# A change to a kernel

A Trainium2 kernel in Tile. Each change is traced through the code before it is run; then its result is given, and at the end why.

## The inputs

From the reference program:

~~~python
D_MODEL = 1024
BATCH = 1
SEQ = 1024
DEPTH = 1
PLE_DIM = 256
BRANCH_WIDTH = D_MODEL // 2
N_BRANCH = 3
FOX_HEAD_DIM = 64
FOX_HEADS = BRANCH_WIDTH // FOX_HEAD_DIM
FOX_WIDTH = FOX_HEADS * FOX_HEAD_DIM
FOX_BLOCK = 128
SC_WIDTH = BRANCH_WIDTH
SC_KERNEL = 3
DN_HEAD_DIM = 128
DN_HEADS = BRANCH_WIDTH // DN_HEAD_DIM
DN_WIDTH = DN_HEADS * DN_HEAD_DIM
DN_CONV = 4
DN_CHUNK = 64
D_FF = 128 * ((8 * D_MODEL // 3 + 127) // 128)
FFN_CONV = 3
EPS = 1e-6
IN_SIZES = (3 * FOX_WIDTH, FOX_HEADS, 3 * SC_WIDTH, 3 * DN_WIDTH, DN_HEADS, DN_HEADS, DN_WIDTH, N_BRANCH * D_MODEL)
IN_WIDTH = sum(IN_SIZES)
kernel_name = 'hybrid_fox_shortconv_gdn_parallel_block'
~~~

The reference program's inputs, by name, type and shape:

~~~text
x: float32 [1, 1024, 1024]
p: float32 [1, 1, 1024, 256]
g_mix: float32 [1, 1024]
w_in: float32 [1, 1024, 8208]
b_fox_f: float32 [1, 8]
fox_q_gain: float32 [1, 64]
fox_k_gain: float32 [1, 64]
sc_conv_w: float32 [1, 3, 512]
dn_conv_w: float32 [1, 4, 1536]
dn_a_log: float32 [1, 4]
dn_dt_bias: float32 [1, 4]
dn_norm_gain: float32 [1, 128]
w_branch: float32 [1, 3, 512, 1024]
w_o: float32 [1, 1024, 1024]
g_ffn: float32 [1, 1024]
w_up: float32 [1, 1024, 5632]
ffn_conv_w: float32 [1, 3, 5632]
w_down: float32 [1, 2816, 1024]
g_ple: float32 [1, 1024]
w_ple_gate: float32 [1, 1024, 1024]
w_ple: float32 [1, 256, 1024]
~~~

## The kernel

This version passes the check below. Parts that the changes do not touch are left out, as marked.

~~~python
from contextlib import ExitStack, contextmanager, nullcontext
import concourse.bass as bass
import concourse.tile as tile
from concourse import mybir
from concourse._compat import with_exitstack
F32 = mybir.dt.float32
F32R = mybir.dt.float32r
AF = mybir.ActivationFunctionType
ALU = mybir.AluOpType
AX = mybir.AxisListType
P = 128
T = 1024
D = 1024
KT = D // P
NF = 22
EPS = 1e-6
BIG = 1e30
LOG2E = 1.4426950408889634
LN2_HI, LN2_LO = 0.693145751953125, 1.4286068203094172e-6
ROUND = 1.5 * 2**23
KEPT = (2, 3)
GROUPS = [KEPT, (0, 1, 4, 5), (6, 8, 10, 7, 9, 11), (12, 13, 14, 15), (16, 18, 20, 17, 19, 21)]
TC_ARGS = dict(schedule_with_timeline_sim=True)
LAG, NDVE, WPOOL = 5, 1, 1
WR, WO, SUMS, SUBS = 2, 5, "gvgv", "vvvvvvg"
PLAIN = 2
MM, PQ, SM1, SM2 = 2, 2, 2, 4
PLAN = {"start": "krr", "tail": "rr", "ahead": "r", "recursion": "rrrrrrrr", "solve": "rrrr",
# ... lines 29 to 37 left out
NB = (slice(0, 512), slice(512, 1024))
C_G1, C_G2, C_G3, C_QG, C_KG, C_SC, C_DN, C_NG, C_FF = 0, 8, 16, 24, 25, 26, 38, 86, 87
NCOL = C_FF + 132
U_FQ, U_FK, U_FV, U_SB, U_SC, U_SV, U_DN, U_Z, U_GT = 0, 4, 8, 12, 16, 20, 24, 36, 40
@with_exitstack
def hybrid_block(ctx: ExitStack, tc: tile.TileContext, I, out, dbg=None):
    nc = tc.nc
    dbg = dbg or {}
    V, S, G, Q = nc.vector, nc.scalar, nc.gpsimd, nc.sync
    uid = [0]
    def nm(s):
        uid[0] += 1
        return f"{s}_{uid[0]}"
    cp = ctx.enter_context(tc.tile_pool(name="cp", bufs=1))
    wp = ctx.enter_context(tc.tile_pool(name="wp", bufs=2))
    xp = ctx.enter_context(tc.tile_pool(name="xp", bufs=16))
    dr = ctx.enter_context(tc.tile_pool(name="dr", bufs=1, space=bass.MemoryType.DRAM))
    scopes, homes = [], {}
    @contextmanager
    def phase(name, psum=None, **roles):
        with ExitStack() as es:
            def pool(n, **k):
                return es.enter_context(tc.tile_pool(name=n, bufs=1, reuse_waits="tile", **k))
            sb = pool(name)
            ps = pool(name + "p", space=bass.MemoryType.PSUM) if psum else None
            old = dict(homes)
            homes.update({r: (sb, n) for r, n in roles.items()})
            homes.update({r: (ps, n) for r, n in (psum or {}).items()})
            scopes.append(sb)
            yield
            scopes.pop()
            homes.clear()
            homes.update(old)
    def pt(tag, bufs, w=512, dt=F32):
        pool, n = homes.setdefault(tag, (scopes[-1], bufs))
        return pool.tile([P, w], dt, tag=tag, name=nm(tag), bufs=n)
    def bank(role):
        pool, n = homes[role]
        return pool.tile([P, 512], F32, tag=role, name=nm(role), bufs=n)
    def mmb():
        return bank("mm")
    def smb():
        return bank("sm")
    def evb():
        return bank("ev")
    def tmp(role="tmp", dt=F32, w=512):
        return pt(role if role in homes else "tmp", 0, 516, dt)[:, 0:w]
    def small(n):
        return cp.tile([P, 8], F32, tag="small", name=nm("small"), bufs=24)[:, 0:n]
    def const(shape, dt, name):
        return cp.tile(shape, dt, tag=name, name=name)
    S.preload_act_table_set("natural_log_exp_and_others")
    cst = const([P, 7, P], F32, "cst")
    cols = const([P, NCOL], F32, "cols")
    rows = const([P, 16], F32, "rows")
    S.dma_start(cols, I["cols"])
    ident, Uf, maskI, maskS, caus, bdf, off32 = (cst[:, i, :] for i in range(7))
    ones_r = const([P, P], F32R, "ones_r")
    def col(i):
        return cols[:, i : i + 1]
    pe = [None]
    def mm(o, l, r, start, stop, more=False):
        pe[0] = nc.tensor.matmul(o, lhsT=l, rhs=r, start=start, stop=stop, skip_group_check=more)
    def split(h, l, x, eng=None):
        S.activation(h, x, AF.Copy)
        (eng or V).tensor_tensor(out=l, in0=x, in1=h.bitcast(F32), op=ALU.subtract)
    weng = [G if WPOOL else V]
    def wraw(src, n=1024):
        wr = wp.tile([P, 1024], F32, tag="wr", name=nm("wr"), bufs=WR)
        Q.dma_start(wr[:, :n], src)
        return wr
    def wsplit(x, eng):
        m = x.shape[-1]
        w = wp.tile([P, 1024], F32R, tag="wo", name=nm("wo"), bufs=WO)
        h, l = w[:, 0:m], w[:, 512 : 512 + m]
        split(h, l, x, eng)
        return h, l
    def wload(src, n=1024, eng=None):
        wr = wraw(src, n)
        return [wsplit(wr[:, c : min(c + 512, n)], eng or weng[0]) for c in range(0, n, 512)]
    def step(ps, w, j, x, nb, first, last):
        h, l = x
        wh, wl = w[j // 4]
        sl = slice(j % 4 * P, j % 4 * P + P)
        mm(ps, wh[:, sl], h[:, NB[nb]], first, False)
        mm(ps, wh[:, sl], l[:, NB[nb]], False, False)
        mm(ps, wl[:, sl], h[:, NB[nb]], False, last)
    def dense(w, kts, mov, evac, koff=0):
        for nb in range(2):
            ps = mmb()
            for j in range(kts):
                step(ps, w, koff + j, mov[j], nb, j == 0, j == kts - 1)
            evac(nb, ps)
    def product(ps, w, xs, more=False):
        wh, wl = w
        for j, x in enumerate(xs):
            sl = slice(j * P, j * P + P)
            h, l = x[:, 0:512], x[:, 512:1024]
            mm(ps, wh[:, sl], h, j == 0 and not more, False, more)
            mm(ps, wh[:, sl], l, False, False, more)
            mm(ps, wl[:, sl], h, False, j == len(xs) - 1, more)
    def operand(x, new):
        o = new()
        split(o[:, 0:512], o[:, 512:1024], x)
        return o
    def moving_sums(b1, b2, new, eng):
        x11, x12, x21, x22 = b1[:, NB[0]], b1[:, NB[1]], b2[:, NB[0]], b2[:, NB[1]]
        t3, t2, t4 = (pt("u", 4) for _ in range(3))
        for e, o, x, y in zip(eng, (t3, x12, t2, t4), (x22, x12, x22, x21), (x12, x11, x12, t2)):
            (G if e == "g" else V).tensor_tensor(out=o, in0=x, in1=y, op=ALU.subtract)
        return {6: operand(t2, new), 5: operand(x12, new), 7: operand(t3, new), 4: operand(t4, new)}
    def wpair(src):
        w = pt("wq", 3, 1024)
        return w, Q.dma_start(w, src).ins
    def stationary(a, b, m):
        a11, a12, a21, a22 = a[:, 0:m], a[:, m : 2 * m], b[:, 0:m], b[:, m : 2 * m]
        s1, s2, s3, s4 = (pt("ws", 3)[:, 0:m] for _ in range(4))
        for e, o, x, y, op in zip(SUMS, (s1, s2, s3, s4), (a21, s1, a11, a12), (a22, a11, a21, s2), (ALU.add,) + (ALU.subtract,) * 3):
            (G if e == "g" else V).tensor_tensor(out=o, in0=x, in1=y, op=op)
        return {k: lambda x=x, e=e: wsplit(x, G if e == "g" else V)
                for k, x, e in zip((1, 4, 2, 6, 3, 7, 5), (a11, a22, a12, s2, s4, s3, s1), SUBS)}
    def seven(pairs, xs):
        old = None
        for new in [*pairs, None]:
            if new:
                w, ev, done = new()
                a, b, c = mmb(), mmb(), mmb()
                s1, u2, v = pt("u", 4), pt("u", 4), pt("u", 4)
                product(a, w[1](), xs[1])
                S.activation(s1, a, AF.Copy)
            if old:
                oa, ob, ou2, ow, oev, odone = old
                product(oa, ow[3](), xs[3], True)
                oev(0, 1, oa)
            if new:
                product(c, w[2](), xs[2])
                ev(0, 0, c, s1)
            if old:
                product(ob, ow[4](), xs[4], True)
                oev(1, 0, ob, ou2)
                odone()
            if new:
                product(a, w[6](), xs[6], True)
                S.activation(u2, a, AF.Copy)
                product(b, w[7](), xs[7])
                product(a, w[5](), xs[5], True)
                S.activation(v, a, AF.Copy)
                ev(1, 1, b, v)
                old = a, b, u2, w, ev, done
    def plain(ws, xs, outs):
        ps = [mmb() for _ in range(4)]
        for k in range(8):
            kt, half = k // 2, k % 2
            for m in range(2):
                wh, wl = ws[2 * m + half]
                sl = slice(kt * P, kt * P + P)
                for nb in range(2):
                    x = xs[half, nb][kt]
                    h, l, o = x[:, 0:512], x[:, 512:1024], ps[2 * m + nb]
                    mm(o, wh[:, sl], h, k == 0, False)
                    mm(o, wh[:, sl], l, False, False)
                    mm(o, wl[:, sl], h, False, k == 7)
        for o, p in zip(outs, ps):
            S.activation(o, p, AF.Copy)
    def rsqrt(ps, scale, neg=False, t=None):
        w = ps.shape[-1]
        y = tmp("y") if w == 512 else small(w)
        if t is None:
            t = tmp("t") if w == 512 else small(w)
        S.activation(t, ps, AF.Ln, scale=scale)
        S.activation(y, t, AF.Exp, scale=-0.5)
        S.activation(t, y, AF.Square)
        V.scalar_tensor_tensor(out=t, in0=t, scalar=(0.5 if neg else -0.5) * scale, in1=ps, op0=ALU.mult, op1=ALU.mult)
        return t, y
    def newton(o, t, y, neg=False):
        V.scalar_tensor_tensor(out=o, in0=t, scalar=-1.5 if neg else 1.5, in1=y, op0=ALU.add, op1=ALU.mult)
    def norm_operand(kt, x, c):
        h, l = (xp.tile([P, T], F32R, tag="xg", name=nm("xg")) for _ in range(2))
        for nb in range(2):
            S.activation(h[:, NB[nb]], x[:, NB[nb]], AF.Copy, scale=col(c + kt))
            V.scalar_tensor_tensor(out=l[:, NB[nb]], in0=x[:, NB[nb]], scalar=col(c + kt),
                                   in1=h.bitcast(F32)[:, NB[nb]], op0=ALU.mult, op1=ALU.subtract)
        return h, l
    def sumsq(acc, x, first, eng=(G, G)):
        for nb in range(2):
            sq = acc[nb] if first else tmp("sq")
            last = S.activation(sq, x[:, NB[nb]], AF.Square).ins
            if not first:
                eng[nb].tensor_tensor(out=acc[nb], in0=acc[nb], in1=sq, op=ALU.add)
        return last
    def make_rstd(acc, between=None):
        r = cp.tile([P, T], F32, tag="rs", name=nm("rs"))
        parts = []
        for nb in range(2):
            h, l = tmp("h", F32R), tmp("l", F32R)
            S.activation(h, acc[nb], AF.Copy)
            V.scalar_tensor_tensor(out=l, in0=acc[nb], scalar=D * EPS / P, in1=h.bitcast(F32),
                                   op0=ALU.add, op1=ALU.subtract)
            parts.append((h, l))
        after = between() if between else None
        for nb in range(2):
            h, l = parts[nb]
            ps = smb()
            with tc.issue_after(after) if after else nullcontext():
                mm(ps, ones_r, h, True, False)
                mm(ps, ones_r, l, False, True)
            newton(r[:, NB[nb]], *rsqrt(ps, 1.0 / D))
        return r
    ydr = [[dr.tile([P, T], F32, tag=f"y{b}{j}", name=f"y{b}{j}") for j in range(4)] for b in range(3)]
    ydn = dr.tile([P, 4, T], F32, tag="ydn", name="ydn")
    qdr = dr.tile([P, 4, T], F32, tag="qdr", name="qdr")
    kdr = dr.tile([P, 4, T], F32, tag="kdr", name="kdr")
    cdr = dr.tile([12, T], F32, tag="cdr", name="cdr")
    vdr = dr.tile([P, 4, T], F32, tag="vdr", name="vdr")
    x2dr, pdr = ([dr.tile([P, T], F32, tag=f"{n}{k}", name=f"{n}{k}") for k in range(8)] for n in ("x2d", "pd"))
    adr = [dr.tile([P, T], F32, tag=f"ad{f}", name=f"ad{f}") for f in range(NF)]
# ... lines 254 to 261 left out
    def first_norm():
# ... lines 263 to 269 left out
        V.tensor_tensor(out=pair[:, :, 1], in0=wsr.rearrange("p (k c) -> p k c", c=16),
                        in1=pair[:, :, 0].bitcast(F32), op=ALU.subtract)
        acc = [pt("acc", 2) for _ in range(2)]
        xr = [pt("xr", 8, T) for _ in range(KT)]
        few, pq, pr_ = ([bank(r) for _ in range(2)] for r in ("sm", "mm", "sm"))
        for kt in range(KT):
# ... lines 276 to 278 left out
            if kt == 0:
                wq = wload(I["win"][U_FQ], eng=V)
            if kt == 2:
                wr, _, _, evac = raw_tile(spare["r"].pop(0), V)
            if kt:
                sumsq(acc, xr[kt - 1], kt == 1, (V, V))
        sumsq(acc, xr[KT - 1], False, (V, V))
        for kt in range(KT):
            for nb in range(2):
# ... lines 288 to 294 left out
        for nb in range(2):
# ... lines 296 to 300 left out
        early[U_FQ] = pq
        rs = make_rstd(acc)
        w, _, _, evac = raw_tile(spare["r"].pop(0))
        for nb in range(2):
# ... lines 305 to 312 left out
        V.tensor_scalar(out=x, in0=x, scalar1=87.0, scalar2=-87.0, op0=ALU.min, op1=ALU.max)
        V.tensor_scalar(out=n, in0=x, scalar1=LOG2E, scalar2=ROUND, op0=ALU.mult, op1=ALU.add)
        V.tensor_scalar(out=n, in0=n, scalar1=-ROUND, scalar2=None, op0=ALU.add)
        V.tensor_scalar(out=k, in0=n, scalar1=127.0, scalar2=None, op0=ALU.add)
        V.tensor_scalar(out=k, in0=k, scalar1=23, scalar2=None, op0=ALU.logical_shift_left)
        V.scalar_tensor_tensor(out=r, in0=n, scalar=-LN2_HI, in1=x, op0=ALU.mult, op1=ALU.add)
        V.scalar_tensor_tensor(out=r, in0=n, scalar=-LN2_LO, in1=r, op0=ALU.mult, op1=ALU.add)
        V.tensor_scalar(out=x, in0=r, scalar1=1.0 / 5040, scalar2=None, op0=ALU.mult)
        for c in (720, 120, 24, 6, 2, 1):
            V.scalar_tensor_tensor(out=x, in0=x, scalar=1.0 / c, in1=r, op0=ALU.add, op1=ALU.mult)
        V.scalar_tensor_tensor(out=x, in0=x, scalar=1.0, in1=k.bitcast(F32), op0=ALU.add, op1=ALU.mult)
    def few_logits(few):
        sm32 = pt("sm32", 1, T)
        for nb, ps in enumerate(few):
            V.tensor_tensor(out=sm32[:32, NB[nb]], in0=ps[:32], in1=rs[:32, NB[nb]], op=ALU.mult)
        pst = smb()
        for t in range(8):
            nc.tensor.transpose(pst[:, t * 32 : t * 32 + 32], sm32[:32, t * P : t * P + P], ident[:32, :32])
        smt = pt("smt", 1, P).rearrange("p (t c) -> p t c", c=16)
        both = pst[:, 0:256].rearrange("p (t k c) -> p t k c", k=2, c=16)
        V.tensor_copy(smt, both[:, :, 0])
        V.tensor_tensor(out=smt, in0=smt, in1=both[:, :, 1], op=ALU.add)
        return smt
    def scalars(smt):
        def flat(tag):
            return pt(tag, 1, 100)
        def byc(t):
            return t[:, 0:96].rearrange("p (c t) -> p c t", t=8)
        def byt(t):
            return t[:, 0:96].rearrange("p (t c) -> p t c", c=12)
        y, ye = flat("Y"), flat("ye")
        Y, Ye = byt(y), byt(ye)
        V.scalar_tensor_tensor(out=Y[:, :, 0:8], in0=smt[:, :, 0:8], scalar=-1.0,
                               in1=rows[:, 0:8].unsqueeze(1).to_broadcast([P, 8, 8]),
                               op0=ALU.mult, op1=ALU.subtract)
        V.tensor_tensor(out=Y[:, :, 8:12], in0=smt[:, :, 12:16],
                        in1=rows[:, 8:12].unsqueeze(1).to_broadcast([P, 8, 4]), op=ALU.add)
        V.scalar_tensor_tensor(out=Ye, in0=Y, scalar=-1.0, in1=Y, op0=ALU.mult, op1=ALU.min)
# ... lines 351 to 354 left out
        V.tensor_scalar(out=z, in0=e, scalar1=2.0, scalar2=None, op0=ALU.add)
        V.reciprocal(z, z)
        V.scalar_tensor_tensor(out=z, in0=z, scalar=2.0, in1=e, op0=ALU.mult, op1=ALU.mult)
        V.scalar_tensor_tensor(out=q, in0=z, scalar=0.25, in1=z, op0=ALU.mult, op1=ALU.mult)
        V.tensor_scalar(out=a, in0=q, scalar1=1.0 / 17, scalar2=None, op0=ALU.mult)
        for c in (15, 13, 11, 9, 7, 5, 3):
            V.scalar_tensor_tensor(out=a, in0=a, scalar=1.0 / c, in1=q, op0=ALU.add, op1=ALU.mult)
        V.scalar_tensor_tensor(out=a, in0=a, scalar=1.0, in1=z, op0=ALU.add, op1=ALU.mult)
        V.scalar_tensor_tensor(out=y[:, 0:96], in0=y[:, 0:96], scalar=0.0, in1=a, op0=ALU.max, op1=ALU.add)
        lf = flat("er")
        V.tensor_scalar(out=byc(lf)[:, 0:8, :], in0=Y[:, :, 0:8].rearrange("p t c -> p c t"), scalar1=-1.0,
                        scalar2=None, op0=ALU.mult)
        V.scalar_tensor_tensor(out=byc(lf)[:, 8:12, :], in0=Y[:, :, 8:12].rearrange("p t c -> p c t"), scalar=-1.0,
                               in1=ye[:, 96:100].unsqueeze(2).to_broadcast([P, 4, 8]), op0=ALU.mult, op1=ALU.mult)
        lfh, lfl = (pt(n, 1, 96, F32R) for n in ("lfh", "lfl"))
        split(lfh, lfl, lf[:, 0:96])
        V.tensor_scalar(out=beta, in0=smt[:, :, 8:12].rearrange("p t c -> p c t"), scalar1=-80.0, scalar2=None,
                        op0=ALU.max)
        S.activation(beta, beta, AF.Exp, scale=-1.0)
        S.activation(beta, beta, AF.Ln, bias=1.0)
        S.activation(beta, beta, AF.Exp, scale=-1.0)
# ... lines 376 to 384 left out
        V.tensor_tensor(out=gall, in0=pg[:, 0:96].rearrange("p (c t) -> p c t", t=8), in1=cpre, op=ALU.add)
# ... lines 386 to 391 left out
        S.activation(eGt, tot[:, 8:12, :], AF.Exp)
        V.tensor_tensor(out=kdx, in0=tot[:, 8:12, :], in1=Gc, op=ALU.subtract)
        S.activation(kdx, kdx, AF.Exp)
        V.scalar_tensor_tensor(out=nbe, in0=eG, scalar=-1.0, in1=beta, op0=ALU.mult, op1=ALU.mult)
    def sq_sum(x, m, eps, q):
        h, l = tmp("h", F32R), tmp("l", F32R)
        S.activation(h, x, AF.Square)
        G.tensor_tensor(out=q, in0=x, in1=x, op=ALU.mult)
        V.scalar_tensor_tensor(out=l, in0=q, scalar=eps, in1=h.bitcast(F32), op0=ALU.add, op1=ALU.subtract)
        ps = evb()
        mm(ps, m, h, True, False)
        mm(ps, m, l, False, True)
        return ps
    def conv_in(nb, prev, k):
        cv = tmp("cv", w=516)
        if nb == 0:
            G.memset(cv[:, 0 : k - 1], 0.0)
        else:
            G.tensor_copy(cv[:, 0 : k - 1], prev[:, 512 : 512 + k - 1])
        return cv
    def conv_out(cv, c0, k):
        o = tmp("o")
        S.activation(o, cv[:, 0:512], AF.Copy, scale=col(c0))
        for i in range(1, k):
            V.scalar_tensor_tensor(out=o, in0=cv[:, i : i + 512], scalar=col(c0 + i), in1=o,
                                   op0=ALU.mult, op1=ALU.add)
        return o
    raw = {}
    def raw_tile(u, eng=None):
        raw[u] = dr.tile([P, T], F32, tag=f"r{u}", name=f"r{u}")
        def f(nb, ps):
            o = tmp("o")
            S.activation(o, ps, AF.Copy)
            Q.dma_start(raw[u][:, NB[nb]], o)
        return wload(I["win"][u], eng=eng), KT, xg, f
    def fox_proj(j):
        def st():
            return pt("st", 10, T, F32R)
        qs, kh, kl, vs = [], [], [], []
        def evac_qk(isq):
            def f(nb, ps):
# ... lines 433 to 440 left out
                def low(o, i, hi):
                    V.scalar_tensor_tensor(out=o, in0=u[i], scalar=g[i], in1=hi.bitcast(F32)[i, s],
                                           op0=ALU.mult, op1=ALU.subtract)
                for e in range(2):
                    a, b = slice(64 * e, 64 * e + 64), slice(64 - 64 * e, 128 - 64 * e)
# ... lines 446 to 454 left out
        def evac_v(nb, ps):
            u = tmp("o")
            V.tensor_tensor(out=u, in0=ps, in1=rs[:, NB[nb]], op=ALU.mult)
            pv = evb()
            for t in range(4):
                nc.tensor.transpose(pv[:, t * P : t * P + P], u[:, t * P : t * P + P], ident)
            p4 = pv.rearrange("p (t h c) -> p t h c", h=2, c=64)
            v4 = vs[nb].rearrange("p t (b c) -> p t b c", c=64)
            S.activation(v4[:, :, 0:4:3, :], p4, AF.Copy)
            V.tensor_tensor(out=v4[:, :, 1:3, :], in0=p4, in1=v4.bitcast(F32)[:, :, 0:4:3, :], op=ALU.subtract)
        def run(kind):
            for o in {"q": (qs,), "k": (kh, kl), "v": (vs,)}[kind]:
                o.extend(st() for _ in range(2))
            if kind == "v":
                vs[:] = [v.rearrange("p (t c) -> p t c", c=256) for v in vs]
            u, f = {"q": (U_FQ, evac_qk(True)), "k": (U_FK, evac_qk(False)), "v": (U_FV, evac_v)}[kind]
            if u + j in early:
                for nb, ps in enumerate(early.pop(u + j)):
                    f(nb, ps)
            else:
                dense(wload(I["win"][u + j]), KT, xg, f)
        return run, (qs, kh, kl, vs)
    def attention_head(j, e):
        hd = 2 * j + e
        cb = pt("cb", 2, T)
        Q.dma_start(cb, cdr[hd].partition_broadcast(P))
        cd = [pt("cd", 2) for _ in range(2)]
        for nb in range(2):
            G.tensor_tensor(out=cd[nb].rearrange("p (t i) -> p t i", i=P), in0=cb[:, NB[nb]].rearrange("p (t i) -> p t i", i=P),
                            in1=caus.unsqueeze(1).to_broadcast([P, 4, P]), op=ALU.add)
        return cb, cd
# ... lines 486 to 525 left out
        py = bank("py")
        def values(i, w, h, l):
            last = i == b
            lv = [vs[(2 * i + k) // 4][:, (2 * i + k) % 4, e * P : e * P + P] for k in range(2)]
            m1 = slice(256, w)
            o1 = py[:, 128:256] if last else py[:, 0:256]
            mm(py[:, 0:256], lv[0], h[:, 0:256], i == 0, False)
            mm(o1, lv[1], h[:, m1], False, False)
            mm(o1, lv[1], l[:, m1], False, False)
            mm(py[:, 0:256], lv[0], l[:, 0:256], False, last)
# ... lines 536 to 551 left out
        V.tensor_tensor(out=yt[a, 0:256], in0=py[a, 0:256], in1=yt[a, 256:512], op=ALU.add)
        Q.dma_start(ydr[0][j][a, 256 * b : 256 * b + 256], yt[a, 0:256])
    eb = [P, 4, P]
    def chunk(t):
        return t.rearrange("p (h i) -> p h i", i=P)
    def hs(h):
        return slice(h * P, h * P + P)
    def dump():
        return pt("dump", 1, P)
    def bc(t, c):
        return t[:, :, c].unsqueeze(2).to_broadcast(eb)
    def cbc(m):
        return m.unsqueeze(1).to_broadcast(eb)
    gdr = {}
    def sigmoid(o):
        sg = tmp("sg")
        V.tensor_scalar(out=sg, in0=o, scalar1=-80.0, scalar2=None, op0=ALU.max)
        S.activation(sg, sg, AF.Exp, scale=-1.0)
        S.activation(sg, sg, AF.Ln, bias=1.0)
        S.activation(sg, sg, AF.Exp, scale=-1.0)
        return sg
    def silu(o):
        sg = sigmoid(o)
        G.tensor_tensor(out=o, in0=o, in1=sg, op=ALU.mult)
        return sg
# ... lines 577 to 579 left out
        def f(nb, ps):
            cv = conv_in(nb, hold.get(0), 4)
            hold[nb] = cv
            V.tensor_tensor(out=cv[:, 3:515], in0=ps, in1=rs[:, NB[nb]], op=ALU.mult)
            o = conv_out(cv, C_DN + 16 * ki + 4 * h, 4)
            sg = silu(o)
            if kind == "k":
                t, y = rsqrt(sq_sum(o, ones_r, EPS / P, sg), 1.0, t=sg)
                G.tensor_tensor(out=o, in0=o, in1=y, op=ALU.mult)
                newton(o, t, o)
            Q.dma_start({"q": qdr, "k": kdr, "v": vdr}[kind][:, h, NB[nb]], o)
        dense(wload(I["win"][U_DN + 4 * ki + h]), KT, xg, f)
    def decay(c, mask, op, sign):
        gb, e = pt("gb", 3), pt("et", 2)
        Q.dma_start(chunk(gb), cdr[8:12, hs(c)].partition_broadcast(P))
        for h in range(4):
            V.scalar_tensor_tensor(out=e[:, hs(h)], in0=gb[:, hs(h)], scalar=Gc[:, h, c : c + 1], in1=mask,
                                   op0=ALU.subtract, op1=op)
        S.activation(e, e, AF.Exp, scale=sign)
        return gb, e
    def dn_solve():
        A, TT = (pt(n, 1, 4096).rearrange("p (x j) -> p x j", j=P) for n in ("A", "TT"))
# ... lines 602 to 613 left out
        LA, TL = pt("LA", 1, 1024), pt("TL", 1, 1024)
# ... lines 615 to 620 left out
        TL = TL.rearrange("p (r c) -> p r c", c=32)
# ... lines 622 to 630 left out
        Ac, Tc = ([x[:, 4 * c : 4 * c + 4, :] for c in range(8)] for x in (A, TT))
        Xs, ws, w2s = [], {}, {}
        def to64(c):
            Xt = pt("X", 8)
# ... lines 635 to 642 left out
            for h in range(4):
                mm(pw[:, hs(h)], A1[:, hs(h)], Xt[:, hs(h)], True, True)
            ws[c] = pt("sw", 2)
            S.activation(ws[c], pw, AF.Copy)
        def add64(c):
            px, pt_ = smb(), smb()
            for h in range(4):
                mm(px[:, hs(h)], Tc[c][:, h, :], ws[c][:, hs(h)], True, True)
            for h in range(4):
                mm(pt_[0:64, h * 64 : h * 64 + 64], ws[c][0:64, h * P : h * P + 64], Tc[c][0:64, h, 0:64], True, True)
            V.tensor_tensor(out=Xs[c], in0=Xs[c], in1=px, op=ALU.subtract)
            t = Tc[c][0:64, :, 0:64]
            V.tensor_tensor(out=t, in0=t, in1=pt_[0:64, 0:256].rearrange("p (h i) -> p h i", i=64), op=ALU.subtract)
        def to128(c):
            p2 = smb()
            for h in range(4):
                mm(p2[0:64, h * 64 : h * 64 + 64], Ac[c][64:128, h, 0:64], chunk(Xs[c])[64:128, h, 64:128], True, True)
            w2s[c] = pt("w2", 2, 256)
            S.activation(w2s[c][0:64], p2[0:64, 0:256], AF.Copy)
        def add128(c):
            p3 = smb()
            for h in range(4):
                f = slice(h * 64, h * 64 + 64)
                mm(p3[0:64, f], Tc[c][0:64, h, 0:64], w2s[c][0:64, f], True, True)
            S.activation(chunk(Xs[c])[0:64, :, 64:128], p3[0:64, 0:256].rearrange("p (h c) -> p h c", c=64),
                         AF.Copy, scale=-1.0)
# ... lines 669 to 681 left out
        V.tensor_tensor(out=chunk(kdt), in0=chunk(pk_), in1=bc(kdx, c), op=ALU.mult)
# ... lines 683 to 685 left out
        V.tensor_tensor(out=chunk(bv), in0=chunk(pv_), in1=bc(beta, c), op=ALU.mult)
# ... lines 687 to 696 left out
        G.tensor_tensor(out=qe, in0=qe, in1=qc, op=ALU.mult)
# ... lines 698 to 700 left out
        V.tensor_tensor(out=pd, in0=ps, in1=et, op=ALU.mult)
# ... lines 702 to 730 left out
    def dn_out(c, Sst, vn, pd, qe):
        po = bank("po")
        for h in range(4):
            if c:
                mm(po[:, hs(h)], qe[:, hs(h)], Sst[:, hs(h)], True, False)
            mm(po[:, hs(h)], pd[:, hs(h)], vn[:, hs(h)], c == 0, True)
        so, s2, ro = small(4), small(4), small(4)
        for h in range(4):
            S.activation(dump(), po[:, hs(h)], AF.Square, accum_out=so[:, h : h + 1])
        V.tensor_scalar(out=s2, in0=ssq_q[:, :, c], scalar1=EPS, scalar2=P * EPS, op0=ALU.add, op1=ALU.mult)
        V.scalar_tensor_tensor(out=so, in0=so, scalar=1.0 / P, in1=s2, op0=ALU.mult, op1=ALU.add)
        newton(ro, *rsqrt(so, 1.0))
        o = pt("on", 1)
        V.tensor_tensor(out=chunk(o), in0=chunk(po), in1=ro.unsqueeze(2).to_broadcast(eb), op=ALU.mult)
        def turn():
            pot = bank("po")
            for h in range(4):
                nc.tensor.transpose(pot[:, hs(h)], o[:, hs(h)], ident)
            yo = pt("yo", 2)
            S.activation(yo, pot, AF.Copy, scale=col(C_NG))
            Q.dma_start(ydn[:, :, hs(c)], chunk(yo))
        return turn
    spare.update({kd: [lambda kd=kd, h=h: dn_tile(kd, h) for h in range(4)] for kd in "kvq"})
    marks = []
    def mark():
        marks.append(pe[0].ins)
    def filler(kinds, back=LAG):
        for k in kinds:
            if spare.get(k):
                with tc.issue_after(marks[max(0, len(marks) - 1 - back)]):
                    f = spare[k].pop(0)
                    f() if k != "r" else dense(*raw_tile(f))
    with phase("fx", psum=dict(mm=MM, ev=1), cv=3, o=4, sg=2, h=1, l=1, y=1,
               smt=1, Y=1, ye=1, en=1, er=1, Yz=1, Yq=1, lfh=1, lfl=1):
        with phase("f0", psum=dict(sm=5), tmp=8):
            rs, few = first_norm()
            smt = few_logits(few)
        with phase("f1", psum=dict(sm=SM1, py=1, pq=PQ)):
            proj = [fox_proj(0)]
            for k in "qk":
# ... lines 771 to 792 left out
            filler(PLAN["tail"])
        with phase("f2", psum=dict(sm=SM2, po=1), X=8, et=2):
            mark()
            filler(PLAN["ahead"], 0)
            with phase("f2s"):
                Xs = dn_solve()
                mark()
                filler(PLAN["solve"], 1)
            with phase("f2t"):
                preps = [dn_prep(0), dn_prep(1)]
                Ss, vns = [None], []
# ... lines 804 to 810 left out
                        turn = dn_out(c - 1, Ss[c - 1], vns[c - 1], *preps[c - 1][3:])
                    if c < 8:
                        if c:
                            turn()
                        if 2 <= c + 1 < 8:
                            preps.append(dn_prep(c + 1))
                        filler(PLAN["steps"][c], 1)
                filler("r" * len(spare["r"]), 0)
                with tc.issue_after(pe[0].ins):
                    turn()
    weng[0] = V
    def xgt():
        return xp.tile([P, T], F32R, tag="xg", name=nm("xg"))
    def big(dt=F32):
        return pt("a", 16, T, dt)
    with phase("la", psum=dict(mm=6, sm=2), a=16, wq=3):
        with phase("me", tmp=9, sg=4, yr=4):
            def yr(w=T):
                return pt("yr", 4, T + 4)[:, 0:w]
            def mul(o, x, y):
                V.tensor_tensor(out=o, in0=x, in1=y, op=ALU.mult)
            def load(d):
                t = yr()
                Q.dma_start(t, d)
                return t
            def short_conv(j):
                c, v, cv = load(raw[U_SC + j]), load(raw[U_SV + j]), yr(T + 2)
                V.memset(cv[:, 0:2], 0.0)
                t = cv[:, 2 : T + 2]
                mul(t, c, v)
                mul(t, t, rs)
                mul(t, t, rs)
                S.activation(c, cv[:, 0:T], AF.Copy, scale=col(C_SC + 3 * j))
                for i in (1, 2):
                    V.scalar_tensor_tensor(out=c, in0=cv[:, i : i + T], scalar=col(C_SC + 3 * j + i), in1=c,
                                           op0=ALU.mult, op1=ALU.add)
                b = load(raw[U_SB + j])
                mul(c, c, b)
                mul(c, c, rs)
                Q.dma_start(ydr[1][j], c)
            def dn_gated(j):
                z, y, sg = load(raw[U_Z + j]), load(ydn[:, j, :]), yr()
                mul(z, z, rs)
                S.activation(sg, z, AF.Sigmoid)
                mul(z, z, sg)
                mul(y, y, z)
                Q.dma_start(ydr[2][j], y)
            fox = [big() for _ in range(4)]
            for j in range(4):
                Q.dma_start(fox[j], ydr[0][j])
            for dt in range(8):
                gdr[dt] = dr.tile([P, T], F32, tag=f"g{dt}", name=f"g{dt}")
                def ev_g(nb, ps, dt=dt):
                    g = tmp()
                    mul(g, ps, rs[:, NB[nb]])
                    S.activation(g, g, AF.Sigmoid)
                    Q.dma_start(gdr[dt][:, NB[nb]], g)
                dense(wload(I["win"][U_GT + 8 + dt]), KT, xg, ev_g)
                (short_conv, dn_gated)[dt // 4](dt % 4)
            merged = [big() for _ in range(8)]
            for b in range(3):
                ys = []
                for j in range(4):
                    y, h, l = load(ydr[b][j]) if b else fox[j], xgt(), xgt()
                    split(h, l, y)
                    ys.append((h, l))
                for d2 in range(4):
                    sgs = {}
                    for dt in (2 * d2, 2 * d2 + 1):
                        for nb in range(2):
                            g = sgs[dt, nb] = pt("sg", 4)
                            Q.dma_start(g, (gdr[dt] if b == 1 else raw[U_GT + 8 * b + dt])[:, NB[nb]])
                            if b != 1:
                                mul(g, g, rs[:, NB[nb]])
                                S.activation(g, g, AF.Sigmoid)
                    w = wload(I["wbr"][4 * b + d2])
                    for dt in (2 * d2, 2 * d2 + 1):
                        def ev_b(nb, ps, dt=dt):
                            m = merged[dt][:, NB[nb]]
                            if b == 0:
                                V.tensor_tensor(out=m, in0=ps, in1=sgs[dt, nb], op=ALU.mult)
                                return
                            t = sgs[dt, nb]
                            V.tensor_tensor(out=t, in0=ps, in1=t, op=ALU.mult)
                            (V if b == 2 and dt > 5 else G).tensor_tensor(out=m, in0=m, in1=t, op=ALU.add)
                        dense(w, 4, ys, ev_b, koff=4 * (dt % 2))
            mh = []
            for dt in range(8):
                h, l = big(F32R), xgt()
                for nb in range(2):
                    split(h[:, NB[nb]], l[:, NB[nb]], merged[dt][:, NB[nb]])
                mh.append((h, l))
            tc.keep_in_program_order(S.preload_act_table_set("natural_log_exp_and_others"))
            acc = [tmp() for _ in range(2)]
            x2s = []
            def ev_o(nb, ps, x2):
                V.tensor_tensor(out=x2[:, NB[nb]], in0=ps, in1=x2[:, NB[nb]], op=ALU.add)
            for dt in range(8):
                x2s.append(big())
                Q.dma_start(x2s[dt], I["xT"][dt])
                if dt == 0:
                    continue
                if dt == 1:
                    ws = [wload(I["wo"][i]) for i in range(2)]
                    ps = [mmb() for _ in range(4)]
                    for kt in range(KT):
                        for i in range(4):
                            step(ps[i], ws[i // 2], kt, mh[kt], i % 2, kt == 0, kt == KT - 1)
                    for i in range(4):
                        ev_o(i % 2, ps[i], x2s[i // 2])
                else:
                    dense(wload(I["wo"][dt]), KT, mh, lambda nb, ps, x2=x2s[dt]: ev_o(nb, ps, x2))
                for i in (0, 1) if dt == 1 else (dt,):
                    summed = sumsq(acc, x2s[i], i == 0, (V, G))
                    Q.dma_start(x2dr[i], x2s[i])
            ph = []
            for k in range(2):
                pr_, h, l = yr(), xgt(), xgt()
                Q.dma_start(pr_, I["pT"][k])
                split(h, l, pr_)
                ph.append((h, l))
            wple = {}
            def ple(dts):
                for dt in dts:
                    if dt % 4 == 0:
                        wple[dt // 4] = wload(I["wple"][dt // 4])
                    def ev_p(nb, ps, dt=dt):
                        t = pt("sg", 4)
                        S.activation(t, ps, AF.Copy)
                        Q.dma_start(pdr[dt][:, NB[nb]], t)
                    dense(wple[dt // 4], 2, ph, ev_p, koff=2 * (dt % 4))
                return pe[0].ins
            rs2 = make_rstd(acc, lambda: ple(range(3)))
            ple(range(3, 8))
            first = [wpair(I["wup"][0])[0], wpair(I["wup"][NF])[0]]
            with tc.issue_after(summed):
                first = [wsplit(x, V) for w in first for x in (w[:, 0:512], w[:, 512:1024])]
        with phase("up"):
            def taps(cv, c0):
                o = pt("o", 3, T)
                S.activation(o, cv[:, 0:T], AF.Copy, scale=col(c0))
                for i in (1, 2):
                    V.scalar_tensor_tensor(out=o, in0=cv[:, i : i + T], scalar=col(c0 + i), in1=o,
                                           op0=ALU.mult, op1=ALU.add)
                return o
            stored = []
            def padded():
                cs = pt("cg", 2, T + 4), pt("cw", 2, T + 4)
                for c in cs:
                    G.memset(c[:, 0:2], 0.0)
                return cs
            def spans(*cs):
                return [c[:, 2 + 512 * nb : 514 + 512 * nb] for c in cs for nb in range(2)]
            acts, ahead = {}, {}
            def fetch(f):
                acts[f], ins = wpair(adr[f])
                return ins
            def gated(f, cg, cv):
                if f == NF - 1:
                    with tc.issue_after(stored[-1]):
                        for g in GROUPS[1][:3]:
                            fetch(g)
                        for dt in range(8):
                            ahead[dt] = big()
                            Q.dma_start(ahead[dt], x2dr[dt])
                o = taps(cg, C_FF + 3 * f)
                sg = cg[:, 2 : T + 2]
                S.activation(sg, o, AF.Sigmoid)
                G.tensor_tensor(out=sg, in0=o, in1=sg, op=ALU.mult)
                o = taps(cv, C_FF + 3 * (NF + f))
                V.tensor_tensor(out=o, in0=o, in1=sg, op=ALU.mult)
                if f in KEPT:
                    acts[f] = xgt(), xgt()
                    split(*acts[f], o)
                else:
                    stored.append(Q.dma_start(adr[f], o).ins)
            def up(f):
                w = stationary(wpair(I["wup"][f])[0], wraw(I["wup"][NF + f]), 512)
                cs = padded()
                def ev(m, nb, ps, more=None):
                    o = cs[m][:, 2 + 512 * nb : 514 + 512 * nb]
                    if more is None:
                        S.activation(o, ps, AF.Copy)
                    else:
                        V.tensor_tensor(out=o, in0=ps, in1=more, op=ALU.add)
                return w, ev, lambda: gated(f, *cs)
            halves = {(h, nb): [] for h in range(2) for nb in range(2)}
            for k in range(4):
                for h in range(2):
                    x = x2s[k + 4 * h]
                    V.scalar_tensor_tensor(out=x, in0=x, scalar=col(C_G2 + k + 4 * h), in1=rs2, op0=ALU.mult, op1=ALU.mult)
                    for nb in range(2):
                        halves[h, nb].append(operand(x[:, NB[nb]], xgt))
            xs = {1: halves[0, 0], 2: halves[1, 0], 3: halves[1, 1], 4: [], 5: [], 6: [], 7: []}
            for f in range(PLAIN):
                cg, cv = padded()
                if f:
                    wa, wb = wpair(I["wup"][f])[0], wpair(I["wup"][NF + f])[0]
                    first = [wsplit(x, V) for x in (wa[:, 0:512], wa[:, 512:1024], wb[:, 0:512], wb[:, 512:1024])]
                plain(first, halves, spans(cg, cv))
                gated(f, cg, cv)
                for k in (2 * f, 2 * f + 1):
                    for i, t in moving_sums(x2s[k], x2s[k + 4], lambda: big(F32R), "vvvv").items():
                        xs[i].append(t)
            seven([lambda f=f: up(f) for f in range(PLAIN, NF)], xs)
        x2 = [ahead[dt] for dt in range(8)]
        with phase("do", u=4, ws=3):
            def act(f):
                if f in KEPT:
                    return
                if f not in acts:
                    ahead["ins"] = fetch(f)
                h, l = xgt(), xgt()
                split(h, l, acts[f])
                acts[f] = h, l
            def down(f, c0):
                xs = {k: [] for k in range(1, 8)}
                room = [xgt] * 6 + [lambda: big(F32R)] * 8 + [lambda: pt("bx", 7, T, F32R)] * 7
                def new():
                    return room.pop()()
                for i in range(3):
                    b1, b2 = (fetch(k) and acts[k] for k in (f[i], f[i + 3]))
                    for k, x in ((1, b1[:, NB[0]]), (2, b2[:, NB[0]]), (3, b2[:, NB[1]])):
                        xs[k].append(operand(x, new))
                    for k, t in moving_sums(b1, b2, new, "vvvv").items():
                        xs[k].append(t)
                def pair(d2):
                    w = [wraw(I["wdn"][:, c : c + 768], 768) for c in range(c0 + 1536 * d2, c0 + 1536 * d2 + 1536, 768)]
                    def ev(m, nb, ps, more=None):
                        o = x2[2 * d2 + m][:, NB[nb]]
                        V.tensor_tensor(out=o if more is None else more, in0=ps, in1=o if more is None else more, op=ALU.add)
                        if more is not None:
                            (G if m == nb else V).tensor_tensor(out=o, in0=o, in1=more, op=ALU.add)
                    return stationary(*w, 384), ev, lambda: None
                seven([lambda d2=d2: pair(d2) for d2 in range(4)], xs)
            c0 = 0
            for g in GROUPS:
                n = len(g)
                if n == 6:
                    down(g, c0)
                    c0 += 6144
                    continue
                for f in g:
                    act(f)
                for d2 in range(4):
                    w = wload(I["wdn"][:, c0 : c0 + 256 * n], 256 * n)
                    c0 += 256 * n
                    for dt in (2 * d2, 2 * d2 + 1):
                        def ev(nb, ps, dt=dt):
                            V.tensor_tensor(out=x2[dt][:, NB[nb]], in0=ps, in1=x2[dt][:, NB[nb]], op=ALU.add)
                        dense(w, n, [acts[f] for f in g], ev, koff=n * (dt % 2))
        with phase("ple", tmp=8, sg=4):
            acc = [tmp() for _ in range(2)]
            xg3 = []
            for dt in range(8):
                sumsq(acc, x2[dt], dt == 0)
                xg3.append(norm_operand(dt, x2[dt], C_G3))
            rs3 = make_rstd(acc)
            for dt in range(8):
                def ev_f(nb, ps, dt=dt):
                    part = pt("sg", 4)
                    with tc.issue_after(ahead["ins"]):
                        Q.dma_start(part, pdr[dt][:, NB[nb]])
                    gs, n = tmp(), 256 if (dt, nb) == (7, 1) else 512
                    for c in range(0, 512, n):
                        g, s = gs[:, c : c + n], slice(512 * nb + c, 512 * nb + c + n)
                        V.tensor_tensor(out=g, in0=ps[:, c : c + n], in1=rs3[:, s], op=ALU.mult)
                        S.activation(g, g, AF.Sigmoid)
                        V.tensor_tensor(out=g, in0=part[:, c : c + n], in1=g, op=ALU.mult)
                        V.tensor_tensor(out=g, in0=g, in1=x2[dt][:, s], op=ALU.add)
                        Q.dma_start(out[dt][:, s], g)
                dense(wload(I["wpg"][dt]), KT, xg3, ev_f)
    for n, o in dbg.items():
        if n.startswith("y"):
            for j in range(4):
                Q.dma_start(o[j], ydr[int(n[1])][j])
def layout(inputs):
    import numpy as np
    a = {k: np.asarray(v) for k, v in inputs.items()}
    f32 = np.float32
    def units(w, kt):
        m = w.shape[1] // P
        return np.ascontiguousarray(w.reshape(kt, P, m, P).transpose(2, 1, 0, 3).reshape(m, P, kt * P))
    w_in = a["w_in"][0]
    big = [w_in[:, 0:1536], w_in[:, 1544:3080], w_in[:, 3080:4616], w_in[:, 4624:8208]]
    small = np.concatenate([w_in[:, 1536:1544], w_in[:, 4616:4624]], axis=1)
    o = {}
    o["xT"] = np.ascontiguousarray(a["x"][0].T.reshape(KT, P, T))
    o["pT"] = np.ascontiguousarray(a["p"][0, 0].T.reshape(2, P, T))
    o["win"] = np.concatenate([units(w, KT) for w in big], axis=0)
    o["wsm"] = np.ascontiguousarray(small.reshape(KT, P, 16).transpose(1, 0, 2).reshape(P, KT * 16))
    wb = a["w_branch"][0].reshape(3, 4, P, 4, 2, P)
    o["wbr"] = np.ascontiguousarray(wb.transpose(0, 3, 2, 4, 1, 5).reshape(12, P, 1024))
    o["wo"] = units(a["w_o"][0], KT)
    o["wup"] = units(a["w_up"][0], KT)
    wd = a["w_down"][0].reshape(NF, P, 4, 2, P)
    o["wdn"] = np.ascontiguousarray(np.concatenate(
        [wd[list(g)].transpose(1, 2, 3, 0, 4).reshape(P, -1) for g in GROUPS], axis=1))
    o["wpg"] = units(a["w_ple_gate"][0], KT)
    wp = a["w_ple"][0].reshape(2, P, 2, 4, P)
    o["wple"] = np.ascontiguousarray(wp.transpose(2, 1, 3, 0, 4).reshape(2, P, 1024))
    def cols(v):
        return v.reshape(-1, P).T
    def taps(w):
        k, c = w.shape
        return w.reshape(k, c // P, P).transpose(2, 1, 0).reshape(P, -1)
    o["cols"] = np.ascontiguousarray(np.concatenate([
        cols(a["g_mix"][0]), cols(a["g_ffn"][0]), cols(a["g_ple"][0]),
        cols(np.concatenate([a["fox_q_gain"][0]] * 2)), cols(np.concatenate([a["fox_k_gain"][0]] * 2)),
        taps(a["sc_conv_w"][0]), taps(a["dn_conv_w"][0]), cols(a["dn_norm_gain"][0]), taps(a["ffn_conv_w"][0]),
    ], axis=1))
    row = np.concatenate([a["b_fox_f"][0], a["dn_dt_bias"][0], a["dn_a_log"][0]])
    o["rows"] = np.ascontiguousarray(np.broadcast_to(row, (P, 16)))
    i, j = np.arange(P)[:, None], np.arange(P)[None, :]
    z = f32(0)
    o["cst"] = np.stack([
        (i == j).astype(f32), (i <= j).astype(f32),
        np.where(j >= i, f32(BIG), f32(-BIG)), np.where(j < i, f32(-BIG), f32(BIG)), np.where(j <= i, z, f32(BIG)),
        (i // 64 == j // 64).astype(f32),
        ((i // 64 == j // 64) & (i // 32 == j // 32 + 1)).astype(f32),
    ], axis=1).astype(f32)
    return o
def kernel(**inputs):
    import numpy as np
    import concourse.bacc as bacc
    from concourse.bass_utils import run_bass_kernel_spmd
    arrays = layout(inputs)
    nc = bacc.Bacc("TRN2", target_bir_lowering=False, num_devices=1, dynamic_dma_scratch_size=1024)
    I = {n: nc.dram_tensor(n, a.shape, F32, kind="ExternalInput").ap() for n, a in arrays.items()}
    out = nc.dram_tensor("outT", (KT, P, T), F32, kind="ExternalOutput").ap()
    with tile.TileContext(nc, **TC_ARGS) as tc:
        hybrid_block(tc, I, out)
    r = run_bass_kernel_spmd(nc, [arrays], core_ids=[0])
    got = np.asarray(r.results[0]["outT"])
    return np.ascontiguousarray(got.reshape(D, T).T).reshape(1, T, D)
~~~

## The check

Each version is built for the chip and then run in the instruction-level simulator with its race detector on. The run must end, and the outputs must be finite and agree with the reference within bounds. A version can fail by a data race, a semaphore race, a deadlock, NaN or inf, wrong values, a read of memory that it has not written, or a refusal by the build. The simulator fills memory that was never written with NaN and refuses most reads of bytes that still belong to an earlier tile. Tile gives a tile its slot at its first write; tiles of one tag take their slots in the order in which the code first writes them, while other ready work may be reordered; a deadlock over slots is found when the kernel is built.

## Change 1, to the kernel above

~~~diff
--- before.py
+++ after.py
@@ -140,18 +140,19 @@
         o = new()
         split(o[:, 0:512], o[:, 512:1024], x)
         return o
-    def moving_sums(b1, b2, new, eng):
+    def moving_sums(b1, b2, new, tag="u"):
         x11, x12, x21, x22 = b1[:, NB[0]], b1[:, NB[1]], b2[:, NB[0]], b2[:, NB[1]]
-        t3, t2, t4 = (pt("u", 4) for _ in range(3))
-        for e, o, x, y in zip(eng, (t3, x12, t2, t4), (x22, x12, x22, x21), (x12, x11, x12, t2)):
-            (G if e == "g" else V).tensor_tensor(out=o, in0=x, in1=y, op=ALU.subtract)
+        t3, t2 = (pt(tag, 4) for _ in range(2))
+        t4 = x21 if tag == "mt" else pt(tag, 4)
+        for o, x, y in ((t3, x22, x12), (x12, x12, x11), (t2, x22, x12), (t4, x21, t2)):
+            V.tensor_tensor(out=o, in0=x, in1=y, op=ALU.subtract)
         return {6: operand(t2, new), 5: operand(x12, new), 7: operand(t3, new), 4: operand(t4, new)}
     def wpair(src):
         w = pt("wq", 3, 1024)
         return w, Q.dma_start(w, src).ins
     def stationary(a, b, m):
         a11, a12, a21, a22 = a[:, 0:m], a[:, m : 2 * m], b[:, 0:m], b[:, m : 2 * m]
-        s1, s2, s3, s4 = (pt("ws", 3)[:, 0:m] for _ in range(4))
+        s1, s2, s3, s4 = (pt("ws", 3, m) for _ in range(4))
         for e, o, x, y, op in zip(SUMS, (s1, s2, s3, s4), (a21, s1, a11, a12), (a22, a11, a21, s2), (ALU.add,) + (ALU.subtract,) * 3):
             (G if e == "g" else V).tensor_tensor(out=o, in0=x, in1=y, op=op)
         return {k: lambda x=x, e=e: wsplit(x, G if e == "g" else V)
@@ -900,7 +901,6 @@
                 for nb in range(2):
                     split(h[:, NB[nb]], l[:, NB[nb]], merged[dt][:, NB[nb]])
                 mh.append((h, l))
-            tc.keep_in_program_order(S.preload_act_table_set("natural_log_exp_and_others"))
             acc = [tmp() for _ in range(2)]
             x2s = []
             def ev_o(nb, ps, x2):
@@ -1010,11 +1010,11 @@
                 plain(first, halves, spans(cg, cv))
                 gated(f, cg, cv)
                 for k in (2 * f, 2 * f + 1):
-                    for i, t in moving_sums(x2s[k], x2s[k + 4], lambda: big(F32R), "vvvv").items():
+                    for i, t in moving_sums(x2s[k], x2s[k + 4], lambda: big(F32R)).items():
                         xs[i].append(t)
             seven([lambda f=f: up(f) for f in range(PLAIN, NF)], xs)
         x2 = [ahead[dt] for dt in range(8)]
-        with phase("do", u=4, ws=3):
+        with phase("do", u=4, ws=3, mt=2, bx=5, wd=2):
             def act(f):
                 if f in KEPT:
                     return
@@ -1025,22 +1025,24 @@
                 acts[f] = h, l
             def down(f, c0):
                 xs = {k: [] for k in range(1, 8)}
-                room = [xgt] * 6 + [lambda: big(F32R)] * 8 + [lambda: pt("bx", 7, T, F32R)] * 7
+                room = [xgt] * 8 + [lambda: big(F32R)] * 8 + [lambda: pt("bx", 5, T, F32R)] * 5
                 def new():
                     return room.pop()()
                 for i in range(3):
                     b1, b2 = (fetch(k) and acts[k] for k in (f[i], f[i + 3]))
                     for k, x in ((1, b1[:, NB[0]]), (2, b2[:, NB[0]]), (3, b2[:, NB[1]])):
                         xs[k].append(operand(x, new))
-                    for k, t in moving_sums(b1, b2, new, "vvvv").items():
+                    for k, t in moving_sums(b1, b2, new, "mt").items():
                         xs[k].append(t)
                 def pair(d2):
-                    w = [wraw(I["wdn"][:, c : c + 768], 768) for c in range(c0 + 1536 * d2, c0 + 1536 * d2 + 1536, 768)]
+                    c = c0 + 1536 * d2
+                    w = pt("wd", 2, 768), wraw(I["wdn"][:, c + 768 : c + 1536], 768)
+                    Q.dma_start(w[0], I["wdn"][:, c : c + 768])
                     def ev(m, nb, ps, more=None):
                         o = x2[2 * d2 + m][:, NB[nb]]
                         V.tensor_tensor(out=o if more is None else more, in0=ps, in1=o if more is None else more, op=ALU.add)
                         if more is not None:
-                            (G if m == nb else V).tensor_tensor(out=o, in0=o, in1=more, op=ALU.add)
+                            V.tensor_tensor(out=o, in0=o, in1=more, op=ALU.add)
                     return stationary(*w, 384), ev, lambda: None
                 seven([lambda d2=d2: pair(d2) for d2 in range(4)], xs)
             c0 = 0
@@ -1063,7 +1065,7 @@
             acc = [tmp() for _ in range(2)]
             xg3 = []
             for dt in range(8):
-                sumsq(acc, x2[dt], dt == 0)
+                sumsq(acc, x2[dt], dt == 0, (V, V))
                 xg3.append(norm_operand(dt, x2[dt], C_G3))
             rs3 = make_rstd(acc)
             for dt in range(8):
~~~

### Trace

1. The hunks, in order.
- `moving_sums`: all four subtractions go to VectorE; `t3`, `t2` take a tag argument; with tag "mt", `t4` is `x21`, written in place.
- `stationary`: "ws" tiles become `m` wide instead of 512 sliced to `m`.
- Phase "me": the second `preload_act_table_set` is removed.
- Phase "up": the call keeps tag "u".
- Phase "do": new roles `mt=2`, `bx=5`, `wd=2`.
- `down`: `room` becomes 8 "xg", 8 "a", 5 "bx"; `moving_sums` gets "mt".
- `pair`: the first weight half loads into a "wd" tile; the adds in `ev` go to VectorE.
- Phase "ple": `sumsq` adds on VectorE.

2. `room` count. Three trips of seven `new()` calls need 21 tiles; 8+8+5 = 21. `pop()` takes from the end. Trip 0: operands 1, 2, 3, 6, 5 in "bx", 7 and 4 in "a". Trip 1: six in "a", operand 4 in "xg". Trip 2: seven in "xg". All 21 are read up to the last pair of `seven`. "bx" holds 5 of 5. "a" holds the 8 `x2` tiles plus 8, which is 16 of 16, as before.

3. Does "xg" (16 slots) deadlock in the first `down`, group (6, 8, 10, 7, 9, 11)? Entering "do", `acts[2]`, `acts[3]` hold 4 slots. Group (0, 1, 4, 5) takes 8 more: 12. `down` takes 8: the first 4 use the slots the up operands freed, and the next 4 need the KEPT tiles, whose last readers are the `dense` matmuls of group 0. Those matmuls need "wr", "wo" and "mm" tiles written earlier in code order than anything in `down`. Do the "wq" slots (3) close a cycle? Fetches 0, 1, 4 hold them, then 5, 6, 7, 8, 9, 10, 11. `acts[0]`, `acts[1]`, `acts[4]`, `acts[5]` are released by their splits, which are earlier "xg" writes than those of `down`. Each `down` trip holds two "wq" tiles and releases both once its seven operands are split. No wait points forward.

4. "xg" for later groups. Group (12, 13, 14, 15) takes 8 while the first `down` holds 8: 16, once group 1's matmuls finish. The second `down` takes 8, which free when the first `seven` ends. Its fetches 16 and 17 can hold "wq" slots, but 12 to 15 are fetched first and their splits depend only on group 1 ending. In "ple", `xg3` takes all 16; `sumsq` reads `x2`, whose last tiles are final only after the last `seven`. Every wait is on code written earlier.

5. "mt" slots. `pt("mt", 4)` uses `homes.setdefault`, so the role's 2 holds and the 4 is ignored. Trip 0: `t3` slot A, `t2` slot B; `t4` takes none. Trip 1's `t3` needs a free slot. Trip 0's `t2` is read by the `t4` subtraction and `operand(t2)` into "bx"; `t3` is read by `operand(t3)` into "a". That "a" slot frees when the up phase's operands are done (first `down`) or when the first `seven` ends (second `down`). Neither depends on "mt". Trip 2 takes the same path through trip 1's "a" tiles. Two slots suffice for two live tiles.

6. In-place `t4`. `tensor_tensor(out=x21, in0=x21, in1=t2)` is an exact overlap, the same form as the existing `x12 = x12 - x11`, elementwise on SBUF fp32 with both inputs from partition 0. Who else reads `x21`? `operand(b2[:, NB[0]], new)` for key 2, which comes before `moving_sums` in the trip; Tile tracks the write-after-read on the tile. `x22` is the other half of `b2` and stays unchanged. After it, only `operand(t4, new)` reads. `acts[k]` of a six-group is freshly fetched by `fetch(k)` and never reread. The values stay `t3 = x22 - x12`, `x12 - x11`, `t2 = x22 - (x12 - x11)`, `t4 = x21 - t2`, in the old order. In "up", tag "u" gives a third tile, so `x2s` is overwritten only at `x12`, unchanged. The removed "u" use in `down` only lightens that tag.

7. "ws" width. In "up", `m` = 512, identical. In "do", `m` = 384: `pt("ws", 3, 384)` returns `[128, 384]`; `wsplit` writes `w[:, 0:384]` and `w[:, 512:896]`, and `product` reads three 128-column slices. Every byte read is written.

8. `pair` and "wd". `w[0]` receives columns c to c+768, `w[1]` c+768 to c+1536, the same ranges as the old list. For the first `down`, c0 = 4·512 + 4·1024 = 6144, so d2 = 0 loads 6144..6912 and 6912..7680, and d2 = 3 ends at 12288. The DMA into `w[0]` is traced before `stationary` reads `a11 = a[:, 0:384]`, `a12 = a[:, 384:768]`. Last readers of `w[0]`: `s4`, `w[1]()`, `w[2]()`, all in the pair's own trip. Pair 2 reuses pair 0's slot after those. The "wr" tile is held until `w[4]()` in the next trip; now only one "wr" per pair is live, so 2 slots cover old and new. Both DMAs write different tiles, so their completion order is immaterial.

9. Space in "do", bytes per partition. Old: u 8192, ws 3·2048 = 6144, bx 7·4096 = 28672; total 43008. New: u 8192, ws 3·1536 = 4608, mt 2·2048 = 4096, bx 20480, wd 2·3072 = 6144; total 43520. Growth is 512. Around it: "a" 65536, "wq" 12288, "xg" 65536, "wr" 8192, "wo" 20480, giving 172032, and 215552 with "do". Phase "up" in the same place holds o 12288, cg and cw 2·2·4112 = 16448, u 8192, ws 6144: 43072, so the new pool exceeds that by 448. The printed "cp" tiles add about 3584 + 876 + 64 + 512 + 4096 + 768 = 9900, giving about 225450. The Trainium skill's page "SBUF — State Buffer" gives 224 KiB active, 229376 bytes; the kernel sets the scratch to 1024, leaving 228352. About 2.9 KB remain for padding and for constants allocated in left-out lines (254 to 261), which cannot be summed.

10. The removed table preload. It carried no data wait. `Ln` and `Exp` in `make_rstd` follow `Sigmoid`. The Trainium skill's page "ScalarE: Activation LUTs" warns that a function missing from the active set gives wrong values, and says a compiler pass puts a load before each activation needing one. In this kernel the first `Sigmoid` in "me" and the `Ln` of `rs3` after the sigmoids of "up" have no explicit preload, so loads are inserted. Only switch time changes.

11. Engine moves. `V.tensor_tensor(out=o, in0=o, in1=more)` and the `sumsq` adds have SBUF operands from partition 0. The add reads `more` just written on VectorE; that read-after-write needs a semaphore, which Tile emits.

12. Weighing. No fault is certain. The possible ones, in order: a build refusal for the 512 extra bytes, then a slot cycle on "mt" or "xg", which steps 3 to 5 did not find. The riskiest new access is the in-place write to `x21`, closed by `xs[k].append(operand(x, new))` reading it first. The version is expected to pass.

Verdict before the run: it passes the check (chance of passing: 80 in 100).

### Result

The version passed the check. It also gave the right result on a Trainium2 chip.

## Why change 1 passed

A near version deadlocked:

~~~text
DeadlockException: Deadlock detected!
Tile a_2186_11479 (needed by I-11480, InstActivation from kernel.py::102) is waiting for a slot of tag 'a' of pool 'la' (bufs=16); all of that tag's slots are held by a_2056_10792, a_2151_11280, a_2152_11283, a_2153_11286, a_2154_11289, a_2157_11298, a_2158_11301, a_2159_11304, a_2160_11307, a_2177_11452, a_2178_11455, a_2179_11458, a_2180_11461, a_2183_11470, a_2184_11473, a_2185_11476.
Tile cw_2238_11746 (needed by I-11748, InstMemset from kernel.py::960) is waiting for a slot of tag 'cw' of pool 'up' (bufs=2); all of that tag's slots are held by cw_2194_11495, cw_2213_11597.
[cut]
~~~

From that version to this one:

~~~diff
--- before.py
+++ after.py
@@ -144,7 +144,8 @@
         x11, x12, x21, x22 = b1[:, NB[0]], b1[:, NB[1]], b2[:, NB[0]], b2[:, NB[1]]
         t3, t2 = (pt(tag, 4) for _ in range(2))
-        for o, x, y in ((t3, x22, x12), (x12, x12, x11), (t2, x22, x12), (x21, x21, t2)):
+        t4 = x21 if tag == "mt" else pt(tag, 4)
+        for o, x, y in ((t3, x22, x12), (x12, x12, x11), (t2, x22, x12), (t4, x21, t2)):
             V.tensor_tensor(out=o, in0=x, in1=y, op=ALU.subtract)
-        return {6: operand(t2, new), 5: operand(x12, new), 7: operand(t3, new), 4: operand(x21, new)}
+        return {6: operand(t2, new), 5: operand(x12, new), 7: operand(t3, new), 4: operand(t4, new)}
     def wpair(src):
         w = pt("wq", 3, 1024)
@@ -901,5 +902,4 @@
                     split(h[:, NB[nb]], l[:, NB[nb]], merged[dt][:, NB[nb]])
                 mh.append((h, l))
-            tc.keep_in_program_order(S.preload_act_table_set("natural_log_exp_and_others"))
             acc = [tmp() for _ in range(2)]
             x2s = []
@@ -1063,5 +1063,4 @@
                         dense(w, n, [acts[f] for f in g], ev, koff=n * (dt % 2))
         with phase("ple", tmp=8, sg=4):
-            tc.keep_in_program_order(S.preload_act_table_set("natural_log_exp_and_others"))
             acc = [tmp() for _ in range(2)]
             xg3 = []
~~~

The change could most easily have broken on the 16 slots of tag "a" in phase "up". The four `moving_sums` calls write 4·4 = 16 operands through `big(F32R)`, all live until `seven` ends, so every `x2s` tile must be released first.

On the last trip (k = 3), 12 operands plus `x2s[3]` and `x2s[7]` hold 14 slots. Operands 6 and 5 take the last two. Operands 7 and 4 need the slots of `x2s[3]` and `x2s[7]`.

The rule is Tile's: a tile keeps its slot until its last use, read or write, has finished. `t4 = x21 if tag == "mt" else pt(tag, 4)` puts `t4` in a "u" tile in "up", so the subtraction is the last reader of `x2s[7]`.

The near version has `4: operand(x21, new)`. That split reads `x2s[7]` and writes the tile that needs its slot. The message fits: `a_2186_11479`, needed by an InstActivation, waits on 4+4+4+3 = 15 operand tiles and one older tile, `a_2056_10792`. That tile is `x2s[7]`: the waiting split reads it, so it must be among the holders, and it is the only holder that is not an operand. The "cw" wait likely follows from it. That deadlock gives no program, so nothing reaches a chip.

In `down` the in-place form is safe. `b2` is a "wq" tile, operand 4 goes to "a" or "xg", and those slots are freed by earlier code.

The trace in hindsight. Steps 2 to 5 closed the slots of "do" with correct counts, but the count that the near version failed on, "a" in "up" at 16 of 16, was never made. Step 6 saw that tag "u" gives a third tile and read it only as keeping values. Step 12 named the write-after-read on `x21` as the risk and missed that the tag condition frees the slot of `x2s[7]`. Step 9 rested on left-out constants and a guess that the scratch of 1024 is in bytes; step 10 inferred that table loads are inserted. The build settles the space doubt, and the right result on the chip settles the table loads.

To carry over. When a temporary becomes an in-place write, check whether the overwritten tile shares a tag with the tile its last reader writes, and count that tag's slots on the last trip at every call site.
